# A change to a kernel

A Trainium2 kernel in Tile. Each change is traced through the code before it is run; then its result is given, and at the end why.

## The inputs

From the reference program:

~~~python
D_MODEL = 4096
BATCH = 1
SEQ = 256
DEPTH = 1
CHUNK = 64
GMLP_BLOCK = 128
GMLP_WIDTH = D_MODEL // 2
GMLP_GROUP_DIM = 128
GMLP_GROUPS = GMLP_WIDTH // GMLP_GROUP_DIM
DN_WIDTH = D_MODEL // 2
DN_HEAD_DIM = 128
DN_HEADS = DN_WIDTH // DN_HEAD_DIM
CONV_WIDTH = 4
NORM_EPS = 1e-6
IN_SIZES = (GMLP_WIDTH, GMLP_WIDTH, GMLP_WIDTH, 3 * DN_WIDTH, DN_WIDTH, DN_HEADS, DN_HEADS, D_MODEL, D_MODEL)
N_IN_COLS = 3 * GMLP_WIDTH + 4 * DN_WIDTH + 2 * DN_HEADS + 2 * D_MODEL
kernel_name = "hybrid_gmlp_gated_deltanet_trunk"
_first_inputs = setup_inputs
_narrow_inputs = setup_inputs
~~~

The reference program's inputs, by name, type and shape:

~~~text
x: float32 [1, 256, 4096]
norm_g: float32 [1, 4096]
w_in: float32 [1, 4096, 22560]
conv_w: float32 [1, 4, 6144]
a_log: float32 [1, 16]
dt_bias: float32 [1, 16]
dn_norm_g: float32 [1, 128]
ln_g: float32 [1, 2048]
ln_b: float32 [1, 2048]
w_s: float32 [1, 16, 128, 128]
b_s: float32 [1, 16, 128]
w_br_gmlp: float32 [1, 2048, 4096]
w_br_dn: float32 [1, 2048, 4096]
w_out: float32 [1, 4096, 4096]
final_g: float32 [4096]
~~~

## The kernel

This version passes the check below. Parts that the changes do not touch are left out, as marked.

~~~python
from contextlib import ExitStack
import numpy as np
import concourse.bass as bass
import concourse.tile as tile
from concourse import mybir
from concourse._compat import with_exitstack
F32 = mybir.dt.float32
F32R = mybir.dt.float32r
AF = mybir.ActivationFunctionType
ALU = mybir.AluOpType
AX = mybir.AxisListType
PSUM = bass.MemoryType.PSUM
DRAM = bass.MemoryType.DRAM
P = 128
S = 256
D = 4096
KT = D // P
W = D // 2
NC = 512
EPS = 1e-6
U0, V0, ZG0, Q0, K0, VV0, ZD0, BA0, GG0, GD0 = (
    0, 2048, 4096, 6144, 8192, 10240, 12288, 14336, 14368, 18464)
KPD = 2
LEAD = 3
BLK = 64
# ... lines 26 to 35 stand in the diff
    V, A, T, G = nc.vector, nc.scalar, nc.tensor, nc.gpsimd
    cst = ctx.enter_context(tc.tile_pool(name="cst", bufs=1))
    xtp = ctx.enter_context(tc.tile_pool(name="xtp", bufs=1))
    wp = ctx.enter_context(tc.tile_pool(name="wp", bufs=4))
    dr = ctx.enter_context(tc.tile_pool(name="dr", bufs=1, space=DRAM))
    pm = ctx.enter_context(tc.tile_pool(name="pm", bufs=6, space=PSUM))
    ps = ctx.enter_context(tc.tile_pool(name="ps", bufs=2, space=PSUM))
    def bank():
        return ps.tile([P, 512], F32, name="side")
    ng = cst.tile([P, KT], F32, name="ng")
# ... lines 46 to 48 left out
    wz = wp.tile([P, KPD, NC], F32R, name="wl")[:, 0]
    V.memset(wz.bitcast(F32), 0.0)
    wb = bank()
    for _ in range(WARM):
        T.matmul(wb, lhsT=wz[:, 0:P], rhs=wz, start=True, stop=True)
    xs = [xtp.tile([P, 2, 4, S], F32R, name=f"xs{k}") for k in range(KT // 4)]
# ... lines 55 to 60 left out
    rstd = cst.tile([P, 2], F32, name="rstd")
    dng = cst.tile([P, P], F32, name="dng")
    alog = cst.tile([P, 16], F32, name="alog")
    dtb = cst.tile([P, 16], F32, name="dtb")
# ... lines 65 to 73 left out
    sgs = [dr.tile([P, 2, NC], F32, name=f"sgs{c}") for c in range(16)]
    V.memset(ones, 1.0)
    V.memset(half, -0.5)
    def after(tiles, src):
        for x in tiles:
            G.tensor_copy(x, src[0:x.shape[0]])
    def rs(out, in_, n):
        G.tensor_tensor(out=out, in0=in_, in1=half[:, 0:n], op=ALU.pow)
    lanes = [[], []]
    wait = [0, 0]
    def step():
        for i, q in enumerate(lanes):
            if wait[i] > 0:
                wait[i] -= 1
                continue
            while q:
                try:
                    n = next(q[0])
                    wait[i] = (n or 1) - 1
                    break
                except StopIteration:
                    q.pop(0)
    def drain(only=None):
        while any(q for i, q in enumerate(lanes) if only is None or i in only):
            step()
    def done_by():
        drain()
    def heads(b):
        return b.rearrange("p (h e) -> p h e", h=4)
    def turn(dst, src, tmp):
        V.transpose(out=tmp, in_=src)
# ... lines 105 to 116 left out
    def fetch(job, k, apart=False):
        raw = wp.tile([P, KPD, NC], F32, name="raw", bufs=5)
        src = job.w[k * P:(k + KPD) * P, job.col:job.col + NC].rearrange("(k p) c -> p k c", p=P)
        if apart:
            for kk in range(KPD):
                nc.sync.dma_start(out=raw[:, kk], in_=src[:, kk])
        else:
            nc.sync.dma_start(out=raw, in_=src)
        return raw
    def split0(raw):
        h = wp.tile([P, KPD, NC], F32R, name="wh")
        l = wp.tile([P, KPD, NC], F32R, name="wl")
        r = xraw.pop(0)
        for kk in range(KPD):
            (V.tensor_copy if kk == 0 else A.copy)(h[:, kk], raw[:, kk])
            V.tensor_tensor(out=l[:, kk], in0=raw[:, kk], in1=h[:, kk].bitcast(F32), op=ALU.subtract)
            split_xk(r, kk, kk)
        return h, l
    def split(raw, end=False):
        pool, tag = (pd, "e") if end else (wp, "")
        h = pool.tile([P, KPD, NC], F32R, name="wh" + tag, bufs=TAIL if end else 4)
        l = pool.tile([P, KPD, NC], F32R, name="wl" + tag, bufs=TAIL if end else 4)
        A.copy(h, raw)
        V.tensor_tensor(out=l, in0=raw, in1=h.bitcast(F32), op=ALU.subtract)
        return h, l
    def mms(job, k, h, l, acc, ms=(0, 1)):
        for kk in range(KPD):
            a, r = job.src(k + kk)
            f, e = k + kk == 0, k + kk == job.nk - 1
            for m in ms:
                xh = a[:, 0, r, m * P:(m + 1) * P]
                xl = a[:, 1, r, m * P:(m + 1) * P]
# ... lines 149 to 198 stand in the diff
                nc.scalar.dma_start(out=xraw[i][:, 0], in_=src[:, 0])
                nc.sync.dma_start(out=xraw[i][:, 1], in_=src[:, 1])
            else:
                nc.sync.dma_start(out=xraw[i], in_=src)
    def split_x(i):
        if i < KT // KPD:
            r = xraw.pop(i)
            for kk in range(KPD):
                split_xk(r, kk, i * KPD + kk)
    def split_xk(r, kk, k):
        g = ng[:, k:k + 1]
        h, l = xs[k // 4][:, 0, k % 4], xs[k // 4][:, 1, k % 4]
# ... lines 211 to 229 stand in the diff
                yield
                A.activation(xt, xt, AF.Square, accum_out=st[:, m * 8 + c:m * 8 + c + 1])
        yield
        ss = cst.tile([P, 2], F32, name="ss")
        V.tensor_reduce(out=ss, in_=st.rearrange("p (m c) -> p m c", m=2), axis=AX.X, op=ALU.add)
        V.tensor_scalar(out=ss, in0=ss, scalar1=1.0 / D, scalar2=EPS, op0=ALU.mult, op1=ALU.add)
# ... lines 236 to 254 stand in the diff
        nc.sync.dma_start(out=dtb, in_=t["dt_bias"].partition_broadcast(P))
        yield 2
        nc.sync.dma_start(out=upr, in_=t["upr"])
        nc.sync.dma_start(out=low, in_=t["low"])
        G.memset(zz, 0.0)
        yield 4
        V.tensor_copy(lowr, low)
# ... lines 262 to 271 stand in the diff
                                 scale=rstd[:, m:m + 1], accum_out=vsum[:, m * 4 + c:m * 4 + c + 1])
                yield
                if c == 3:
                    yield from ln_gen()
# ... lines 276 to 281 stand in the diff
        V.tensor_scalar(out=mu, in0=mu, scalar1=1.0 / W, scalar2=None, op0=ALU.mult)
        for m in range(2):
            for c in range(4):
                v = vg[m][:, c * NC:(c + 1) * NC]
                V.tensor_scalar(out=v, in0=v, scalar1=mu[:, m:m + 1], scalar2=None, op0=ALU.subtract)
                j = pb.tile([P, NC], F32, name="xt", bufs=3)
                A.activation(j, v, AF.Square, accum_out=s2[:, m * 4 + c:m * 4 + c + 1])
                yield
        r = pb.tile([P, 2], F32, name="r")
        V.tensor_reduce(out=r, in_=s2.rearrange("p (m c) -> p m c", m=2), axis=AX.X, op=ALU.add)
        V.tensor_scalar(out=r, in0=r, scalar1=1.0 / W, scalar2=EPS, op0=ALU.mult, op1=ALU.add)
        r2 = pb.tile([P, 2], F32, name="r2")
        rs(r2, r, 2)
        yield 2
        for c in range(4):
            for m in range(2):
                v = vg[m][:, c * NC:(c + 1) * NC]
                V.scalar_tensor_tensor(out=v, in0=v, scalar=r2[:, m:m + 1],
                                       in1=lng[:, c * NC:(c + 1) * NC], op0=ALU.mult, op1=ALU.mult)
                V.tensor_tensor(out=v, in0=v, in1=lnb[:, c * NC:(c + 1) * NC], op=ALU.add)
                yield
# ... lines 303 to 308 stand in the diff
                for m in range(2):
                    A.activation(u[:, m], acc[m], AF.Gelu, scale=rstd[:, m:m + 1])
                yield
            lanes[0].append(gen())
        return f
# ... lines 314 to 319 stand in the diff
                yield
                u = gu.pop(c)
                for m in range(2):
                    V.tensor_tensor(out=z[:, m], in0=z[:, m], in1=u[:, m], op=ALU.mult)
                    b = bank()
                    for i in range(4):
                        g = c * 4 + i
                        T.matmul(b[:, i * P:(i + 1) * P], lhsT=wst[:, g], rhs=vg[m][:, g * P:(g + 1) * P],
                                 start=True, stop=True)
                    yield
                    for i in range(4):
                        g = c * 4 + i
                        o = z[:, m, i * P:(i + 1) * P]
                        V.scalar_tensor_tensor(out=o, in0=b[:, i * P:(i + 1) * P], scalar=bs[:, g:g + 1],
                                               in1=o, op0=ALU.add, op1=ALU.mult)
                    yield
                for m in range(2):
                    zm = heads(z[:, m])
                    yield from turn(zm, zm, pb.tile([P, 4, P], F32, name="yt", bufs=2))
                    nc.sync.dma_start(out=ygs[c][:, :, m * P:(m + 1) * P], in_=zm)
# ... lines 340 to 349 stand in the diff
        V.tensor_tensor(out=hl[:, 0:KT, 1], in0=w, in1=hl[:, 0:KT, 0].bitcast(F32), op=ALU.subtract)
        yield 2
        b = bank()
        for k in range(KT):
            T.matmul(b, lhsT=hl[:, k:k + 2].rearrange("p k e c -> p (k e c)"), rhs=xs[k // 4][:, :, k % 4],
# ... lines 355 to 361 stand in the diff
        for m in range(2):
            T.transpose(out=b[:, m * P:m * P + BLK], in_=bt[:, 0, m * P:(m + 1) * P], identity=ident[0:BLK, 0:BLK])
            T.transpose(out=b[:, m * P + BLK:(m + 1) * P], in_=bt[:, 1, m * P:(m + 1) * P],
# ... lines 365 to 395 stand in the diff
            V.tensor_scalar(out=p, in0=p, scalar1=1.0 / n, scalar2=None, op0=ALU.add)
        V.tensor_tensor(out=p, in0=p, in1=q, op=ALU.mult)
        V.scalar_tensor_tensor(out=p, in0=p, scalar=2.0, in1=zp, op0=ALU.mult, op1=ALU.add)
        for m in range(2):
            V.scalar_tensor_tensor(out=gl[:, m], in0=p[:, m], scalar=-1.0, in1=ea, op0=ALU.mult, op1=ALU.mult)
        yield
        V.tensor_copy(glh, gl)
        V.tensor_tensor(out=gll, in0=gl, in1=glh.bitcast(F32), op=ALU.subtract)
        b = bank()
        T.matmul(b[:, 0:16], lhsT=upr, rhs=gl[:, 1], start=True, stop=True)
        T.matmul(b[:, 16:32], lhsT=low, rhs=gl[:, 0], start=True, stop=True)
# ... lines 407 to 422 stand in the diff
        return a.unsqueeze(2).broadcast_to([P, 4, P])
    def done_conv(kind, g):
        c0 = {"q": 0, "k": W, "v": 2 * W}[kind] + g * NC
# ... lines 426 to 440 stand in the diff
                        nc.sync.dma_start(out=h, in_=pre[i:i + S].rearrange("(m p) c -> p m c", m=2))
                    yield 2
                    for m in range(2):
                        if i == 3:
                            V.tensor_tensor(out=x[:, m], in0=x[:, m], in1=cw, op=ALU.mult)
                        else:
                            V.tensor_tensor(out=h[:, m], in0=h[:, m], in1=cw, op=ALU.mult)
                            V.tensor_tensor(out=x[:, m], in0=x[:, m], in1=h[:, m], op=ALU.add)
                yield
                A.activation(x, x, AF.Silu)
                if kind == "v":
                    vtk[g] = x
                    return
                ss = pa.tile([P, 2, 4], F32, name="ss" + kind)
                for m in range(2):
                    sq = tmp2()
                    A.activation(sq, heads(x[:, m]), AF.Square)
                    V.tensor_reduce(out=ss[:, m], in_=sq, axis=AX.X, op=ALU.add)
                yield
                sf = ss.rearrange("p m h -> p (m h)")
                V.tensor_scalar(out=sf, in0=sf, scalar1=EPS, scalar2=None, op0=ALU.add)
                r = pa.tile([P, 2, 4], F32, name="r" + kind)
                rf = r.rearrange("p m h -> p (m h)")
                rs(rf, sf, 8)
# ... lines 465 to 471 stand in the diff
                if kind == "k":
                    ktk[g], kTs[g] = x, xT
                else:
                    qTs[g] = xT
                    lanes[1].append(dn_gen(g))
                yield
            lanes[0].append(gen())
        return f
    def done_zd(g):
        def f(acc):
            z = pa.tile([P, 2, 4, P], F32, name="zg", bufs=2)
            zgs[g] = z
            def gen():
                for m in range(2):
                    A.activation(z[:, m], acc[m].rearrange("p (h e) -> p h e", h=4), AF.Silu,
                                 scale=rstd[:, m:m + 1])
                yield
                V.tensor_tensor(out=z.rearrange("p m h e -> p (m h) e"), in0=z.rearrange("p m h e -> p (m h) e"),
                                in1=dng.unsqueeze(1).broadcast_to([P, 8, P]), op=ALU.mult)
                yield
            lanes[0].append(gen())
        return f
    def dn_gen(g):
        kT, qT, kt, vt = kTs.pop(g), qTs.pop(g), ktk.pop(g), vtk.pop(g)
# ... lines 496 to 499 left out
        for m in range(2):
            gh = pa.tile([P, 4, P], F32R, name="tmp2", bufs=4)
            gw = pa.tile([P, 4, P], F32R, name="tmp2", bufs=4)
# ... lines 503 to 530 left out
            nts.append(nt)
            ats.append(at)
        yield
        for m in range(2):
            for i in range(4):
                nc.sync.dma_start(
# ... lines 537 to 543 stand in the diff
        yield 2
        for c in range(4):
            nc.sync.dma_start(out=nl[c * SUB:(c + 1) * SUB], in_=nscr)
        yield 6
        done = 0.0
        for j in range(SUB - 1):
            n = SUB - 1 - j
            tv = tm[:, :, 0:n]
            V.tensor_tensor(out=tv, in0=xs[:, :, j:j + 1].broadcast_to([P, 8, n]),
                            in1=nl[:, j, j + 1:].unsqueeze(1).broadcast_to([P, 8, n]), op=ALU.mult)
            V.tensor_tensor(out=xs[:, :, j + 1:], in0=xs[:, :, j + 1:], in1=tv, op=ALU.subtract)
            done += 2 * (8 * n / 0.96 + 70)
            if done > (700 if lanes[0] else 1250):
# ... lines 557 to 564 stand in the diff
            nc.sync.dma_start(out=xscr[:, c * 8:(c + 1) * 8], in_=xs[c * SUB:(c + 1) * SUB])
        yield 3
        for m in range(2):
            for i in range(4):
                nc.sync.dma_start(
                    out=xts[m][i * SUB:(i + 1) * SUB, :, i * SUB:(i + 1) * SUB],
# ... lines 571 to 573 left out
        x0 = [tmp2() for _ in range(2)]
# ... lines 575 to 635 left out
        for m in range(2):
            v, xt, nt, at, o = heads(vt[:, m]), xts[m], nts[m], ats[m], os[m]
# ... lines 638 to 672 left out
        s2 = pa.tile([P, 2, 4], F32, name="s2")
# ... lines 674 to 678 left out
        V.tensor_scalar(out=s2, in0=s2, scalar1=1.0 / P, scalar2=EPS, op0=ALU.mult, op1=ALU.add)
        r = pa.tile([P, 2, 4], F32, name="r8")
        rs(r.rearrange("p m h -> p (m h)"), s2.rearrange("p m h -> p (m h)"), 8)
        yield
        zg = zgs.pop(g)
        for m in range(2):
            o = os[m]
            V.tensor_tensor(out=o, in0=o, in1=bc(r[:, m]), op=ALU.mult)
            V.tensor_tensor(out=o, in0=o, in1=zg[:, m], op=ALU.mult)
            yield
# ... lines 689 to 704 stand in the diff
    ys = {}
# ... lines 706 to 713 stand in the diff
                nc.sync.dma_start(out=yr, in_=(ygs + yds)[i])
                ys[i] = pc.tile([P, 2, 4, S], F32R, name=f"ys{i}")
                yield 2
                A.copy(ys[i][:, 0], yr)
                yield
                V.tensor_tensor(out=ys[i][:, 1], in0=yr, in1=ys[i][:, 0].bitcast(F32), op=ALU.subtract)
                yield
        lanes[1].append(gen())
    sig, part = {}, {}
    def before_br(i):
        def f():
            sig[i] = pc.tile([P, 2, NC], F32, name="sg", bufs=4)
            nc.sync.dma_start(out=sig[i], in_=sgs[i])
        return f
    def done_br(i):
        d, second = i // 2, i % 2
        def f(acc):
            s = sig.pop(i)
            def gen():
                for m in range(2):
                    V.tensor_tensor(out=s[:, m], in0=acc[m], in1=s[:, m], op=ALU.mult)
                if not second:
                    part[d] = s
                    yield
                    return
                q = part.pop(d)
                for m in range(2):
                    V.tensor_tensor(out=s[:, m], in0=s[:, m], in1=q[:, m], op=ALU.add)
                yield
                tt = pc.tile([P, 2, 4, P], F32, name="yr", bufs=1)
                for m in range(2):
                    sm, ms = heads(s[:, m]), slice(m * P, (m + 1) * P)
                    yield from turn(sm, sm, tt[:, m])
                    A.copy(xs[d][:, 0, :, ms], sm)
                    V.tensor_tensor(out=xs[d][:, 1, :, ms], in0=sm, in1=xs[d][:, 0, :, ms].bitcast(F32),
                                    op=ALU.subtract)
                    yield
            lanes[0].append(gen())
        return f
    phd = ExitStack()
    pd = None
    fin = {}
    def open_d():
# ... lines 757 to 763 stand in the diff
    xin = {}
    def before_out(c):
        def f():
            if c == 0:
                open_d()
            xin[c] = [pd.tile([P, NC], F32, name="xin", bufs=4) for _ in range(2)]
            for m in range(2):
                nc.sync.dma_start(out=xin[c][m], in_=t["x"][m * P:(m + 1) * P, c * NC:(c + 1) * NC])
            fin[c] = pd.tile([P, NC], F32, name="fg", bufs=2)
            nc.sync.dma_start(out=fin[c], in_=t["final_g"][c * NC:(c + 1) * NC].partition_broadcast(P))
        return f
    def done_out(c):
# ... lines 776 to 782 left out
        def f(acc, only=None):
            if only is not None:
                one(acc, only)
                store(only)
                return
            def gen():
                for m in range(2):
                    one(acc, m)
                yield
                if c == 6:
                    pre = fin["pre"]
                    V.tensor_reduce(out=pre, in_=fin["s"].rearrange("p (m c) -> p m c", m=2)[:, :, 0:7],
                                    axis=AX.X, op=ALU.add)
                    V.tensor_scalar(out=pre, in0=pre, scalar1=1.0 / D, scalar2=EPS, op0=ALU.mult, op1=ALU.add)
            lanes[0].append(gen())
        return f
    def store(m):
        ss = pd.tile([P, 1], F32, name="ssf", bufs=2)
        V.scalar_tensor_tensor(out=ss, in0=fin["s"][:, m * 8 + 7:m * 8 + 8], scalar=1.0 / D,
                               in1=fin["pre"][:, m:m + 1], op0=ALU.mult, op1=ALU.add)
        r = pd.tile([P, 1], F32, name="rf", bufs=2)
        rs(r, ss, 1)
        for i, (a, b) in enumerate(((0, 256), (256, 768), (768, 1280), (1280, 1792), (1792, 2304), (2304, 2816),
# ... lines 806 to 809 left out
            else:
                A.activation(o, o, AF.Copy, scale=r)
            nc.sync.dma_start(out=t["out"][m * P:(m + 1) * P, a:b], in_=o)
    def xsrc(k):
# ... lines 814 to 847 stand in the diff
    "xT": (D, S), "x": (S, D), "norm_g": (P, KT), "w_in": (D, 22560), "conv_w": (4, 3 * W),
    "a_log": (16,), "dt_bias": (16,), "dn_norm_g": (P,), "ln_g": (W,), "ln_b": (W,),
    "w_sT": (P, 16, P), "b_sT": (P, 16), "w_br_gmlp": (W, D), "w_br_dn": (W, D), "w_out": (D, D),
    "final_g": (D,), "ident": (P, P), "upr": (P, P), "low": (P, P), "delta": (P, 8, SUB),
}
def build():
    import concourse.bacc as bacc
    nc = bacc.Bacc("TRN2", target_bir_lowering=False, num_devices=1)
    aps = {n: nc.dram_tensor(n, s, F32, kind="ExternalInput").ap() for n, s in _SHAPES.items()}
    aps["out"] = nc.dram_tensor("out", (S, D), F32, kind="ExternalOutput").ap()
# ... lines 858 to 887 left out
~~~

## The check

Each version is built for the chip and then run in the instruction-level simulator with its race detector on. The run must end, and the outputs must be finite and agree with the reference within bounds. A version can fail by a data race, a semaphore race, a deadlock, NaN or inf, wrong values, a read of memory that it has not written, or a refusal by the build. The simulator fills memory that was never written with NaN and refuses most reads of bytes that still belong to an earlier tile. Tile gives a tile its slot at its first write; tiles of one tag take their slots in the order in which the code first writes them, while other ready work may be reordered; a deadlock over slots is found when the kernel is built. The race detector takes semaphore waits and drains, with what follows from them, as order. Queue order serves between TensorE's matmuls and transposes, except in the row-tile case below; on another engine it does not order a compute instruction's write after an earlier compute instruction's read, whatever the distance. It also counts as data races, when nothing orders them, two engines on one PSUM bank and 32-partition quadrant, reads included; two matmuls from different row tiles of one tiling mode into one bank and quadrant; and two Pool instructions in which different Q7 cores both read or both write the same 16 partitions, the cores being counted from each operand's start partition. A wait on an engine's compute instruction covers its earlier compute instructions. Most reads of SBUF or PSUM bytes last written under another tensor's name are refused, padding included.

## Change 1, to the kernel above

~~~diff
--- before.py
+++ after.py
@@ -26,10 +26,19 @@
 SUB = 32
 TAIL = 5
 WARM = 9
+SEVEN = (0, 2, 4, 6, 7, 9, 11, 12, 14)
 class Job:
     def __init__(self, w, col, nk, src, done, before=None):
         self.w, self.col, self.nk, self.src = w, col, nk, src
         self.done, self.before = done, before
+class Block:
+    def __init__(self, w, col, nk, src, forms, done, before=None):
+        self.w, self.col, self.nk, self.src, self.forms = w, col, nk, src, forms
+        self.done, self.before = done, before
+class Piece:
+    def __init__(self, job, k, kind, raws, first=False, last=False, retire=()):
+        self.job, self.k, self.kind, self.raws = job, k, kind, raws
+        self.first, self.last, self.retire = first, last, retire
 @with_exitstack
 def trunk(ctx, tc, t):
     nc = tc.nc
@@ -149,50 +158,161 @@
                 T.matmul(acc[m], lhsT=xh, rhs=h[:, kk], start=f, stop=False)
                 T.matmul(acc[m], lhsT=xh, rhs=l[:, kk], start=False, stop=False)
                 T.matmul(acc[m], lhsT=xl, rhs=h[:, kk], start=False, stop=e)
+    def block_acc():
+        acc = {n: pm.tile([P, 512], F32, name="acc") for n in ("P1", "P6", "P7", "P5", "P4", "P2")}
+        acc["P3"], acc["P8"] = bank(), bank()
+        return acc
+    def plain(job, k, m):
+        a, r = job.src(k)
+        return [a[:, i, r, m * P:(m + 1) * P] for i in range(2)]
+    def quad_mms(p, h, l, acc):
+        job, q = p.job, p.k // 2
+        sm = job.forms.get(q)
+        def form(i):
+            return [sm[:, e, i] for e in range(2)]
+        def x(m, kk):
+            return plain(job, p.k + kk, m)
+        work = {
+            "a": lambda: (("P1", x(0, 0), 0),),
+            "b": lambda: (("P6", form(1), 1), ("P5", form(0), 0)),
+            "d": lambda: (("P7", form(2), 0), ("P4", x(1, 1), 1)),
+            "c": lambda: (("P2", x(0, 1), 1), ("P3", form(3), 0)),
+            "n0": lambda: (("P8", x(1, 0), 0), ("P4", x(1, 0), 1), ("P2", x(0, 0), 1), ("P3", x(0, 0), 0)),
+            "n1": lambda: (("P8", x(1, 1), 0), ("P4", x(1, 1), 1), ("P2", x(0, 1), 1), ("P3", x(0, 1), 0)),
+        }[p.kind]()
+        for name, (xh, xl), i in work:
+            job.left[name] -= 1
+            f, e = name not in job.begun, job.left[name] == 0
+            job.begun.add(name)
+            T.matmul(acc[name], lhsT=xh, rhs=h[:, i], start=f, stop=False)
+            T.matmul(acc[name], lhsT=xh, rhs=l[:, i], start=False, stop=False)
+            T.matmul(acc[name], lhsT=xl, rhs=h[:, i], start=False, stop=e)
+    def block_pieces(job):
+        out = []
+        n = job.nk // 2
+        job.left, job.begun, job.tt = {}, set(), {}
+        for q in range(n):
+            kinds = "abdc" if q in job.forms else ("n0", "n1")
+            for j, kind in enumerate(kinds):
+                out.append(Piece(job, 2 * q, kind, [(job, 2 * q), (job, 2 * q + 1)],
+                                 q == 0 and j == 0, q == n - 1 and j == len(kinds) - 1,
+                                 {"c": [(job, 2 * q), (job, 2 * q + 1)], "n0": [(job, 2 * q)],
+                                  "n1": [(job, 2 * q + 1)]}.get(kind, [])))
+                for name in {"a": ("P1",), "b": ("P6", "P5"), "d": ("P7", "P4"), "c": ("P2", "P3")}.get(
+                        kind, ("P8", "P4", "P2", "P3")):
+                    job.left[name] = job.left.get(name, 0) + 1
+        return out
+    def cut(h, l, src):
+        A.copy(h, src)
+        V.tensor_tensor(out=l, in0=src, in1=h.bitcast(F32), op=ALU.subtract)
+    def quad_split(p, raw):
+        r0, r1 = raw
+        if p.kind == "a":
+            t12 = px.tile([P, 2, NC], F32, name="tt", bufs=3)
+            t34 = px.tile([P, 2, NC], F32, name="tt", bufs=3)
+            V.tensor_tensor(out=t12[:, 0], in0=r0[:, 0], in1=r0[:, 1], op=ALU.add)
+            V.tensor_tensor(out=t12[:, 1], in0=t12[:, 0], in1=r1[:, 0], op=ALU.subtract)
+            h = px.tile([P, 1, NC], F32R, name="s2", bufs=7)
+            l = px.tile([P, 1, NC], F32R, name="s2", bufs=7)
+            cut(h, l, r0[:, 1:2])
+            V.tensor_tensor(out=t34[:, 0], in0=r0[:, 1], in1=t12[:, 1], op=ALU.subtract)
+            V.tensor_tensor(out=t34[:, 1], in0=r1[:, 1], in1=t12[:, 1], op=ALU.subtract)
+            p.job.tt[p.k] = t12, t34
+            return h, l
+        h = wp.tile([P, KPD, NC], F32R, name="wh")
+        l = wp.tile([P, KPD, NC], F32R, name="wl")
+        cut(h, l, {"b": lambda: p.job.tt[p.k][0], "d": lambda: p.job.tt.pop(p.k)[1],
+                   "c": lambda: r1, "n0": lambda: r0, "n1": lambda: r1}[p.kind]())
+        return h, l
     def stream():
-        units = [(j, k) for j in jobs for k in range(0, j.nk, KPD)]
-        raws, sp, acc, late = {}, {}, None, []
-        for i in range(len(units) + LEAD):
-            if i == 0:
-                for n in range(4):
-                    raws[n] = fetch(*units[n], n == 0)
+        pieces = []
+        for j in jobs:
+            if isinstance(j, Block):
+                pieces += block_pieces(j)
+            else:
+                for k in range(0, j.nk, KPD):
+                    pieces.append(Piece(j, k, "std", [(j, k)], k == 0, k + KPD == j.nk, [(j, k)]))
+        order = []
+        for p in pieces:
+            order += [r for r in p.raws if r not in order[-2:]]
+        raws, home, sp, acc, late = {}, {}, {}, None, []
+        room = {"wp": 5, "x": 1}
+        state = dict(got=0, made=0, pairs=0, mm=0)
+        def get(upto):
+            while state["got"] < min(upto, len(order)):
+                n = state["got"]
+                j, k = order[n]
+                quad = isinstance(j, Block)
+                where = "wp" if room["wp"] else "x" if room["x"] and quad else None
+                if where is None:
+                    return
+                if n > 3:
                     first_x(n)
-            elif i + 3 < len(units):
-                first_x(i + 3)
-                raws[i + 3] = fetch(*units[i + 3])
-            if i < len(units):
-                if i == 0:
-                    sp[i] = split0(raws.pop(i))
+                room[where] -= 1
+                home[j, k] = where
+                if not quad:
+                    raws[j, k] = fetch(j, k, n == 0)
                 else:
-                    split_x(i)
-                    sp[i] = split(raws.pop(i), i >= len(units) - TAIL)
-            n = i - LEAD
-            if n >= 0:
-                j, k = units[n]
-                if k == 0:
-                    if j.before:
-                        j.before()
-                    acc = [pm.tile([P, 512], F32, name="acc") for _ in range(2)]
-                u = sp.pop(n)
-                if n < len(units) - TAIL:
-                    mms(j, k, *u, acc)
-                    if k + KPD == j.nk:
-                        j.done(acc)
-                    step()
-                else:
-                    drain()
-                    mms(j, k, *u, acc, (0,))
-                    late.append((k, u))
+                    raw = (wp if where == "wp" else px).tile([P, KPD, NC], F32, name="raw",
+                                                             bufs=5 if where == "wp" else 1)
+                    nc.sync.dma_start(out=raw, in_=j.w[k * P:(k + 1) * P, j.col:j.col + 2 * NC].rearrange(
+                        "p (c n) -> p c n", c=2))
+                    raws[j, k] = raw
+                if n < 4:
+                    first_x(n)
+                state["got"] += 1
+        def make():
+            p = pieces[state["made"]]
+            n = order.index(p.raws[-1])
+            get(n + (4 if p.kind == "std" else 5))
+            if state["made"] == 0:
+                sp[0] = split0(raws[p.raws[0]])
+            elif p.kind == "std":
+                split_x(state["made"])
+                sp[state["made"]] = split(raws[p.raws[0]], state["made"] >= len(pieces) - TAIL)
+            else:
+                sp[state["made"]] = quad_split(p, [raws.get(r) for r in p.raws])
+            for r in p.retire:
+                raws.pop(r)
+                room[home.pop(r)] += 1
+            state["made"] += 1
+            state["pairs"] += p.kind != "a"
+        for c, p in enumerate(pieces):
+            while state["made"] < len(pieces) and (
+                    state["pairs"] < LEAD + 1 or pieces[state["made"]].kind == "a") and state["made"] <= c + 5:
+                make()
+            j = p.job
+            if p.first:
+                if j.before:
+                    j.before()
+                acc = block_acc() if isinstance(j, Block) else [pm.tile([P, 512], F32, name="acc") for _ in range(2)]
+            u = sp.pop(c)
+            if isinstance(j, Block):
+                quad_mms(p, *u, acc)
+                j.done(acc, p)
+            elif c < len(pieces) - TAIL:
+                mms(j, p.k, *u, acc)
+                if p.last:
+                    j.done(acc)
+            else:
+                drain()
+                mms(j, p.k, *u, acc, (0,))
+                late.append((p.k, u))
+            state["pairs"] -= p.kind != "a"
+            state["mm"] += {"a": 3, "b": 6, "c": 6, "d": 6}.get(p.kind, 12)
+            if state["mm"] >= 12:
+                state["mm"] -= 12
+                step()
         j.done(acc, 0)
         for k, u in late:
             mms(j, k, *u, acc, (1,))
         j.done(acc, 1)
-    phb = ExitStack()
-    pb = phb.enter_context(tc.tile_pool(name="pb", bufs=1))
+    phx = ExitStack()
+    px = phx.enter_context(tc.tile_pool(name="px", bufs=1))
     xraw = {}
     def first_x(i):
         if i < KT // KPD:
-            xraw[i] = pb.tile([P, KPD, S], F32, name="xraw", bufs=4)
+            xraw[i] = px.tile([P, KPD, S], F32, name="s2", bufs=7)
             src = t["xT"][i * KPD * P:(i + 1) * KPD * P, :].rearrange("(k p) s -> p k s", p=P)
             if i == 0:
                 nc.scalar.dma_start(out=ng, in_=t["norm_g"])
@@ -211,19 +331,13 @@
         A.activation(h, r[:, kk], AF.Copy, scale=g)
         V.scalar_tensor_tensor(out=l, in0=r[:, kk], scalar=g, in1=h.bitcast(F32),
                                op0=ALU.mult, op1=ALU.subtract)
-    lng = pb.tile([P, W], F32, name="lng")
-    lnb = pb.tile([P, W], F32, name="lnb")
-    wst = pb.tile([P, 16, P], F32, name="wst")
-    bs = pb.tile([P, 16], F32, name="bs")
-    vg = [pb.tile([P, W], F32, name=f"vg{m}") for m in range(2)]
-    vsum = pb.tile([P, 8], F32, name="vsum")
-    st = pb.tile([P, 16], F32, name="st")
+    st = px.tile([P, 16], F32, name="st")
     def norm_gen():
         yield 12
         xend = xs[KT // 4 - 1][:, 1, 3, S - 1:S].bitcast(F32)
         for m in range(2):
             for c in range(8):
-                xt = pb.tile([P, NC], F32, name="xt", bufs=3)
+                xt = px.tile([P, NC], F32, name="s2", bufs=7)
                 if m == 0 and c < 3:
                     after([xt[:, 0:1]], xend)
                 nc.sync.dma_start(out=xt, in_=t["x"][m * P:(m + 1) * P, c * NC:(c + 1) * NC])
@@ -236,19 +350,11 @@
         rs(rstd, ss, 2)
         yield
     def const_gen():
-        yield 36
-        zz = pb.tile([3, NC], F32, name="zz")
-        after([lng[:, 0:1], lnb[:, 0:1], wst[:, 0, 0:1], bs[:, 0:1], dng[:, 0:1], alog[:, 0:1], dtb[:, 0:1],
+        yield 20
+        zz = px.tile([3, NC], F32, name="zz")
+        after([dng[:, 0:1], alog[:, 0:1], dtb[:, 0:1],
                ident[:, 0:1], upr[:, 0:1], low[:, 0:1], zz[:, 0:1]], rstd[:, 1:2])
         nc.sync.dma_start(out=ident, in_=t["ident"])
-        nc.sync.dma_start(out=lng, in_=t["ln_g"].partition_broadcast(P))
-        yield 2
-        nc.sync.dma_start(out=lnb, in_=t["ln_b"].partition_broadcast(P))
-        yield 2
-        nc.sync.dma_start(out=wst, in_=t["w_sT"])
-        yield 2
-        G.memset(wst[64:P, :, 0:64], 0.0)
-        nc.sync.dma_start(out=bs, in_=t["b_sT"])
         nc.sync.dma_start(out=dng, in_=t["dn_norm_g"].partition_broadcast(P))
         yield 2
         nc.sync.dma_start(out=alog, in_=t["a_log"].partition_broadcast(P))
@@ -262,10 +368,61 @@
         for p in pres.values():
             nc.sync.dma_start(out=p[0:3], in_=zz)
             yield
+    gforms = {q: px.tile([P, 2, 4, P], F32R, name=f"gf{q}") for q in SEVEN}
+    def sums(dst, a):
+        V.tensor_tensor(out=dst[:, 0], in0=a[:, 0, 1], in1=a[:, 1, 1], op=ALU.add)
+        V.tensor_tensor(out=dst[:, 2], in0=a[:, 0, 0], in1=a[:, 0, 1], op=ALU.subtract)
+        V.tensor_tensor(out=dst[:, 1], in0=dst[:, 0], in1=a[:, 0, 0], op=ALU.subtract)
+        V.tensor_tensor(out=dst[:, 3], in0=a[:, 1, 0], in1=dst[:, 1], op=ALU.subtract)
+    def forms_gen():
+        yield 15
+        for q in SEVEN:
+            x = xs[q // 2]
+            k0 = 2 * q % 4
+            a = px.tile([P, 2, 2, P], F32, name="s2", bufs=7)
+            f = px.tile([P, 4, P], F32, name="s2", bufs=7)
+            V.tensor_tensor(out=a.rearrange("p k m s -> p k (m s)"), in0=x[:, 0, k0:k0 + 2].bitcast(F32),
+                            in1=x[:, 1, k0:k0 + 2].bitcast(F32), op=ALU.add)
+            sums(f, a)
+            cut(gforms[q][:, 0], gforms[q][:, 1], f)
+            yield 2 if q % 4 else 1
     lanes[0].append(norm_gen())
     lanes[1].append(const_gen())
+    lanes[1].append(forms_gen())
+    phb, phv = ExitStack(), ExitStack()
+    pb = pv = None
+    late_ = {}
+    def open_v():
+        nonlocal pv
+        pv = phv.enter_context(tc.tile_pool(name="pv", bufs=1, side="right", reuse_waits="tile"))
+        late_["vg"] = [pv.tile([P, W], F32, name=f"vg{m}") for m in range(2)]
+        late_["vsum"] = pv.tile([P, 8], F32, name="vsum")
+    def open_b():
+        nonlocal pb
+        pha.close()
+        pb = phb.enter_context(tc.tile_pool(name="pb", bufs=1, reuse_waits="tile"))
+        lng, lnb = (pb.tile([P, W], F32, name=n) for n in ("lng", "lnb"))
+        wst, bs = pb.tile([P, 16, P], F32, name="wst"), pb.tile([P, 16], F32, name="bs")
+        late_.update(lng=lng, lnb=lnb, wst=wst, bs=bs)
+        nc.sync.dma_start(out=lng, in_=t["ln_g"].partition_broadcast(P))
+        yield 2
+        nc.sync.dma_start(out=lnb, in_=t["ln_b"].partition_broadcast(P))
+        yield 2
+        nc.sync.dma_start(out=wst, in_=t["w_sT"])
+        nc.sync.dma_start(out=bs, in_=t["b_sT"])
+        yield 2
+        G.memset(wst[64:P, :, 0:64], 0.0)
+        late_["open"] = True
+    def need_b():
+        while "open" not in late_:
+            step()
     def done_v(c):
         def f(acc):
+            if c == 0:
+                drain((0,))
+                phq.close()
+                open_v()
+            vg, vsum = late_["vg"], late_["vsum"]
             def gen():
                 for m in range(2):
                     A.activation(vg[m][:, c * NC:(c + 1) * NC], acc[m], AF.Gelu,
@@ -276,6 +433,9 @@
             lanes[0].append(gen())
         return f
     def ln_gen():
+        while "open" not in late_:
+            yield
+        vg, vsum, lng, lnb = (late_[n] for n in ("vg", "vsum", "lng", "lnb"))
         mu = pb.tile([P, 2], F32, name="mu")
         s2 = pb.tile([P, 8], F32, name="s2")
         V.tensor_reduce(out=mu, in_=vsum.rearrange("p (m c) -> p m c", m=2), axis=AX.X, op=ALU.add)
@@ -303,6 +463,7 @@
     gu = {}
     def done_u(c):
         def f(acc):
+            need_b()
             u = pb.tile([P, 2, NC], F32, name="gu", bufs=2)
             gu[c] = u
             def gen():
@@ -314,6 +475,7 @@
     def done_z(c):
         def f(acc):
             z = pb.tile([P, 2, NC], F32, name="zt", bufs=2)
+            vg, wst, bs = late_["vg"], late_["wst"], late_["bs"]
             def gen():
                 for m in range(2):
                     A.activation(z[:, m], acc[m], AF.Silu, scale=rstd[:, m:m + 1])
@@ -340,10 +502,10 @@
             lanes[0].append(gen())
         return f
     def ba_gen():
-        w = pb.tile([P, KT, 32], F32, name="gu", bufs=2)
+        w = pq.tile([P, KT, 32], F32, name="tok4", bufs=3)
         nc.sync.dma_start(out=w, in_=t["w_in"][:, BA0:BA0 + 32].rearrange("(k p) c -> p k c", p=P))
         yield 6
-        hl = pb.tile([P, KT + 1, 2, 32], F32R, name="bahl")
+        hl = pa.tile([P, KT + 1, 2, 32], F32R, name="big")
         V.memset(hl[:, KT].bitcast(F32), 0.0)
         A.copy(hl[:, 0:KT, 0], w)
         yield
@@ -355,7 +517,7 @@
                      start=k == 0, stop=k == KT - 1)
             if k % 4 == 3:
                 yield
-        bt = pb.tile([BLK, 2, S], F32, name="bt")
+        bt = pa.tile([BLK, 2, S], F32, name="tmp2", bufs=4)
         A.copy(bt, b[0:BLK].rearrange("p (e s) -> p e s", e=2))
         yield 2
         b = bank()
@@ -365,31 +527,31 @@
                         identity=ident[0:BLK, 0:BLK])
         yield
         bv = b[:, 0:S].rearrange("p (m c) -> p m c", m=2)
-        ba = pb.tile([P, 2, 32], F32, name="ba")
+        ba = pa.tile([P, 2, 32], F32, name="ba")
         A.copy(ba, bv[:, :, 32:64])
         V.tensor_tensor(out=ba, in0=ba, in1=bv[:, :, 64:96], op=ALU.add)
         V.tensor_tensor(out=ba, in0=ba, in1=bv[:, :, 0:32], op=ALU.add)
-        z = pb.tile([P, 2, 16], F32, name="z")
+        z = pa.tile([P, 2, 16], F32, name="z")
         for m in range(2):
             A.activation(beta[:, m], ba[:, m, 0:16], AF.Sigmoid, scale=rstd[:, m:m + 1])
             V.scalar_tensor_tensor(out=z[:, m], in0=ba[:, m, 16:32], scalar=rstd[:, m:m + 1],
                                    in1=dtb, op0=ALU.mult, op1=ALU.add)
         yield
-        zp = pb.tile([P, 2, 16], F32, name="zp")
+        zp = pa.tile([P, 2, 16], F32, name="zp")
         V.tensor_scalar(out=zp, in0=z, scalar1=0.0, scalar2=None, op0=ALU.max)
-        u = pb.tile([P, 2, 16], F32, name="u")
+        u = pa.tile([P, 2, 16], F32, name="u")
         V.scalar_tensor_tensor(out=u, in0=zp, scalar=-2.0, in1=z, op0=ALU.mult, op1=ALU.add)
         A.activation(u, u, AF.Exp)
-        ea = pb.tile([P, 16], F32, name="ea")
+        ea = pa.tile([P, 16], F32, name="ea")
         A.activation(ea, alog, AF.Exp)
         yield
-        q = pb.tile([P, 2, 16], F32, name="q")
+        q = pa.tile([P, 2, 16], F32, name="q")
         V.tensor_scalar(out=q, in0=u, scalar1=2.0, scalar2=None, op0=ALU.add)
         V.reciprocal(q, q)
         V.tensor_tensor(out=q, in0=q, in1=u, op=ALU.mult)
-        q2 = pb.tile([P, 2, 16], F32, name="q2")
+        q2 = pa.tile([P, 2, 16], F32, name="q2")
         V.tensor_tensor(out=q2, in0=q, in1=q, op=ALU.mult)
-        p = pb.tile([P, 2, 16], F32, name="p")
+        p = pa.tile([P, 2, 16], F32, name="p")
         V.tensor_scalar(out=p, in0=q2, scalar1=1.0 / 19, scalar2=1.0 / 17, op0=ALU.mult, op1=ALU.add)
         for n in (15, 13, 11, 9, 7, 5, 3, 1):
             V.tensor_tensor(out=p, in0=p, in1=q2, op=ALU.mult)
@@ -407,16 +569,19 @@
         A.activation(gam, b[:, 0:16], AF.Exp)
         A.activation(kdec, b[:, 16:32], AF.Exp)
         yield
-    pha = ExitStack()
-    pa = None
+    pha, phq = ExitStack(), ExitStack()
+    pa = pq = None
     def open_a():
-        nonlocal pa
+        nonlocal pa, pq
         done_by()
-        phb.close()
-        pa = pha.enter_context(tc.tile_pool(name="pa", bufs=1))
+        phx.close()
+        pa = pha.enter_context(tc.tile_pool(name="pa", bufs=1, reuse_waits="tile"))
+        pq = phq.enter_context(tc.tile_pool(name="pq", bufs=1, side="right", reuse_waits="tile"))
+        lanes[1].append(ba_gen())
+    dn_done = [0]
     kTs, qTs, ktk, vtk, zgs = {}, {}, {}, {}, {}
     def tok4():
-        return pa.tile([P, 2, NC], F32, name="tok4", bufs=4)
+        return pq.tile([P, 2, NC], F32, name="tok4", bufs=3)
     def tmp2():
         return pa.tile([P, 4, P], F32, name="tmp2", bufs=4)
     def bc(a):
@@ -426,15 +591,17 @@
         pre = pres[kind, g]
         def f(acc):
             def gen():
+                while dn_done[0] < g - 1:
+                    yield
                 x = (tok4() if kind == "q" else
-                     pa.tile([P, 2, NC], F32, name=kind + "tok", bufs=2 if kind == "v" else 1))
+                     pa.tile([P, 2, NC], F32, name=kind + "tok", bufs=2))
                 for m in range(2):
                     A.activation(x[:, m], acc[m], AF.Copy, scale=rstd[:, m:m + 1])
                 yield
                 nc.sync.dma_start(out=pre[3:].rearrange("(m p) c -> p m c", m=2), in_=x)
                 yield
                 for i in (3, 0, 1, 2):
-                    cw = pa.tile([P, NC], F32, name="cw", bufs=2)
+                    cw = pq.tile([P, NC], F32, name="cw", bufs=2)
                     nc.sync.dma_start(out=cw, in_=t["conv_w"][i, c0:c0 + NC].partition_broadcast(P))
                     if i < 3:
                         h = tok4()
@@ -465,7 +632,7 @@
                 if kind == "q":
                     G.tensor_scalar(out=rf, in0=rf, scalar1=float(P) ** -0.5, scalar2=None, op0=ALU.mult)
                 yield 2
-                xT = pa.tile([P, 4, S], F32, name=kind + "T")
+                xT = pa.tile([P, 4, S], F32, name=kind + "T", bufs=2)
                 for m in range(2):
                     V.tensor_tensor(out=heads(x[:, m]), in0=heads(x[:, m]), in1=bc(r[:, m]), op=ALU.mult)
                     yield from turn(xT[:, :, m * P:(m + 1) * P], heads(x[:, m]), tmp2())
@@ -537,7 +704,7 @@
                     out=nscr.rearrange("(m i h) a b -> m i a h b", m=2, i=4)[m, i],
                     in_=nts[m][i * SUB:(i + 1) * SUB, :, i * SUB:(i + 1) * SUB])
             yield
-        nl = pa.tile([P, SUB, SUB], F32, name="nl")
+        nl = pa.tile([P, SUB, SUB], F32, name="big")
         xs = pa.tile([P, 8, SUB], F32, name="xs")
         tm = pa.tile([P, 8, SUB], F32, name="tm")
         nc.sync.dma_start(out=xs, in_=t["delta"])
@@ -557,8 +724,8 @@
                 done = 0.0
                 yield
         xscr = dr.tile([32, SUB, SUB], F32, name="xscr", bufs=2)
-        big = pa.tile([P, 6, 4, P], F32, name="big")
-        xts, os, w, st_ = [big[:, 0], big[:, 1]], [big[:, 2], big[:, 3]], big[:, 4], big[:, 5]
+        big = pa.tile([P, 4, 4, P], F32, name="big")
+        xts, os, w, st_ = [big[:, 0], big[:, 1]], [heads(vt[:, m]) for m in range(2)], big[:, 2], big[:, 3]
         G.memset(big[:, 0:2], 0.0)
         yield 2
         for c in range(4):
@@ -689,16 +856,50 @@
         for m in range(2):
             yield from turn(os[m], os[m], tmp2())
             nc.sync.dma_start(out=yds[g][:, :, m * P:(m + 1) * P], in_=os[m])
+        dn_done[0] = g + 1
+        if g == 3:
+            yield from open_b()
     def done_gate(i):
         def f(acc):
             z = (pc.tile([P, 2, NC], F32, name="sg", bufs=4) if pc else
-                 tok4())
+                 pb.tile([P, 2, NC], F32, name="gu", bufs=2) if pb else px.tile([P, 2, NC], F32, name="sg", bufs=3))
             def gen():
                 for m in range(2):
                     A.activation(z[:, m], acc[m], AF.Sigmoid, scale=rstd[:, m:m + 1])
                 yield
                 nc.sync.dma_start(out=sgs[i], in_=z)
             lanes[0].append(gen())
+        return f
+    def sums_out(acc, p, z):
+        job = p.job
+        z0, z1 = z
+        for need, do in (
+                ("P1", lambda: A.copy(z1[:, 0], acc["P1"])),
+                ("P6", lambda: V.tensor_tensor(out=z0[:, 0], in0=acc["P6"], in1=z1[:, 0], op=ALU.add)),
+                ("P7", lambda: V.tensor_tensor(out=z1[:, 1], in0=z0[:, 0], in1=acc["P7"], op=ALU.subtract)),
+                ("P5", lambda: V.tensor_tensor(out=z0[:, 0], in0=acc["P5"], in1=z0[:, 0], op=ALU.subtract)),
+                ("P5", lambda: V.tensor_tensor(out=z0[:, 1], in0=acc["P5"], in1=z1[:, 1], op=ALU.subtract)),
+                ("P4", lambda: V.tensor_tensor(out=z1[:, 1], in0=acc["P4"], in1=z1[:, 1], op=ALU.add)),
+                ("P2", lambda: V.tensor_tensor(out=z1[:, 0], in0=acc["P2"], in1=z1[:, 0], op=ALU.add)),
+                ("P3", lambda: V.tensor_tensor(out=z0[:, 0], in0=acc["P3"], in1=z0[:, 0], op=ALU.add)),
+                ("P8", lambda: V.tensor_tensor(out=z0[:, 1], in0=acc["P8"], in1=z0[:, 1], op=ALU.add))):
+            while job.left[need]:
+                yield
+            do()
+    def done_gates(i0):
+        def f(acc, p):
+            job = p.job
+            if p.first:
+                job.z = [px.tile([P, 2, NC], F32, name="sg", bufs=3) for _ in range(2)]
+                job.out = sums_out(acc, p, job.z)
+            if next(job.out, "end") == "end":
+                def gen():
+                    for c in range(2):
+                        for m in range(2):
+                            A.activation(job.z[c][:, m], job.z[c][:, m], AF.Sigmoid, scale=rstd[:, m:m + 1])
+                        yield
+                        nc.sync.dma_start(out=sgs[i0 + 2 * c], in_=job.z[c])
+                lanes[0].append(gen())
         return f
     phc = ExitStack()
     pc = None
@@ -706,8 +907,9 @@
     def open_c():
         nonlocal pc
         done_by()
-        pha.close()
-        pc = phc.enter_context(tc.tile_pool(name="pc", bufs=1))
+        phv.close()
+        phb.close()
+        pc = phc.enter_context(tc.tile_pool(name="pc", bufs=1, reuse_waits="tile"))
         def gen():
             for i in range(8):
                 yr = pc.tile([P, 4, S], F32, name="yr", bufs=1)
@@ -757,7 +959,7 @@
         nonlocal pd
         done_by()
         phc.close()
-        pd = phd.enter_context(tc.tile_pool(name="pd", bufs=1))
+        pd = phd.enter_context(tc.tile_pool(name="pd", bufs=1, reuse_waits="tile"))
         fin["o"] = [pd.tile([P, D], F32, name=f"fo{m}") for m in range(2)]
         fin["s"] = pd.tile([P, 16], F32, name="fs")
         fin["pre"] = pd.tile([P, 2], F32, name="pre")
@@ -814,34 +1016,33 @@
         return xs[k // 4], k % 4
     win = t["w_in"]
     jobs = []
+    gcol = (GG0, GD0)
+    for i in (0, 2):
+        jobs.append(Job(win, GG0 + i // 2 * NC, KT, xsrc, done_gate(i)))
+    for i in (1, 4, 5, 8, 9, 12):
+        jobs.append(Block(win, gcol[i % 2] + i // 2 * NC, KT, xsrc, gforms, done_gates(i)))
+    for g in range(4):
+        jobs.append(Job(win, VV0 + g * NC, KT, xsrc, done_conv("v", g)))
+        jobs.append(Job(win, K0 + g * NC, KT, xsrc, done_conv("k", g)))
+        jobs.append(Job(win, Q0 + g * NC, KT, xsrc, done_conv("q", g)))
+        jobs.append(Job(win, ZD0 + g * NC, KT, xsrc, done_zd(g)))
+    def first_a(acc, f=jobs[8].done):
+        open_a()
+        f(acc)
+    jobs[8].done = first_a
     for c in range(4):
         jobs.append(Job(win, V0 + c * NC, KT, xsrc, done_v(c)))
     for c in range(4):
         jobs.append(Job(win, U0 + c * NC, KT, xsrc, done_u(c)))
         jobs.append(Job(win, ZG0 + c * NC, KT, xsrc, done_z(c)))
-    for g in range(4):
-        jobs.append(Job(win, VV0 + g * NC, KT, xsrc, done_conv("v", g)))
-        jobs.append(Job(win, K0 + g * NC, KT, xsrc, done_conv("k", g)))
-        jobs.append(Job(win, Q0 + g * NC, KT, xsrc, done_conv("q", g)))
-        jobs.append(Job(win, ZD0 + g * NC, KT, xsrc, done_zd(g)))
-        for i in range(g * 3, 16 if g == 3 else g * 3 + 3):
-            d, second = i // 2, i % 2
-            jobs.append(Job(win, (GD0 if second else GG0) + d * NC, KT, xsrc, done_gate(i),
-                            open_c if i == 14 else None))
+    for i in (13, 15):
+        jobs.append(Job(win, GD0 + i // 2 * NC, KT, xsrc, done_gate(i), open_c if i == 15 else None))
     for i in range(16):
         d, second = i // 2, i % 2
         jobs.append(Job(t["w_br_dn"] if second else t["w_br_gmlp"], d * NC, KT // 2,
                         (lambda k, s=second * 4: (ys[s + k // 4], k % 4)), done_br(i), before_br(i)))
     for c in range(8):
         jobs.append(Job(t["w_out"], c * NC, KT, xsrc, done_out(c), before_out(c)))
-    def start_ba(acc, f=jobs[10].done):
-        f(acc)
-        lanes[1].append(ba_gen())
-    jobs[10].done = start_ba
-    def first_a(acc, f=jobs[12].done):
-        open_a()
-        f(acc)
-    jobs[12].done = first_a
     stream()
     phd.close()
 _SHAPES = {
~~~

### Trace

1. Hunks in order.
- Line 26: adds `SEVEN` (nine quads), `Block`, `Piece`.
- Line 149: `block_acc` (six `pm` banks and both `side` banks), `quad_mms`, `block_pieces`, `quad_split` (tags `tt`, `s2`, `wh`, `wl`), and a rewritten `stream()` with `get`/`make`; `xraw` moves to `px` tag `s2`, bufs 7.
- Line 211: `st` and `xt` move to `px`; the `lng`, `lnb`, `wst`, `bs`, `vg` tiles go.
- Line 236: `const_gen` starts with `yield 20` instead of `yield 36`, with fewer loads.
- Line 262: `gforms`, `sums`, `forms_gen`, lane appends, `open_v`, `open_b`, `need_b`.
- Lines 262 to 314: `done_v`, `ln_gen` and `done_z` take tiles from `late_`, and `done_u` calls `need_b`.
- Lines 340 to 407: `ba_gen` moves to `pa`/`pq`, and `open_a` changes.
- Lines 426 to 557: conv and DeltaNet tiles get new pools and bufs; `os` becomes views of `vt`.
- Lines 689 to 757: `dn_done`, `open_b` at g 3, gate output, `sums_out`, `done_gates`, pool closings.
- Line 814: the new job order.

2. Is the seven-product algebra right? Write A for x with (m, k) and b for w with (k, column). `sums` gives S1=A10+A11, S2=S1-A00, S3=A00-A10, S4=A01-S2. `quad_split` gives t12=(b00+b01, T2=b00+b01-b10) and t34=(b01-T2, b11-T2).
- `z1[:,0]` = P1+P2 = A00·b01+A01·b11.
- U2 = P1+P6 = (A10+A11)T2 - A00·b00 + A00·b10. U2-P7 = A10·b01+A11·T2, and P4 completes it to A10·b01+A11·b11.
- P5-U2+P3 = A00·b00+A01·b10.
- P5-(U2-P7) = A10·b00+A11·b10.

All four outputs are right. The `n0`/`n1` products go to P8, P4, P2 and P3, which are the last additions of their outputs. This closes.

3. Do the accumulation flags hold? `job.left` counts each name per piece, and `begun` gives one start per name. P3 and P8 sit in separate banks. P1 ends at quad 14. The last `n1` (quad 15) brings P4, P2, P3 and P8 to 0, so `sums_out` ends exactly on the last piece. This closes.

4. Does the raw bookkeeping lose a tile? `room` is 5+1. Piece `a` wants its pair and four more, which is six. Piece `n1` uses `raws.get`, so the retired r0 is None and unused. The reads of a retired raw are issued before its room returns. This closes.

5. How fast does `step()` run? A std piece adds 12 to `state["mm"]`, so there is one step per std piece. Jobs 0 and 1 are `Job`s with KT=32 and KPD=2, so 16 pieces each: pieces 0 to 31, steps 1 to 32. Piece 32 is the first Block's `a` for quad 0, and piece 33 is its `b`. Piece 32 adds 3 and makes no step. No `before` or `drain` comes between them: `done_gate` only appends to lane 0, and these pieces are far from `TAIL`.

6. When does `norm_gen` write `rstd`? Step 1 takes `yield 12`, so wait is 11 and the generator resumes at step 13. At c=12 four pairs are ahead, so `split_x(15)` was already issued and `xend` is written. Sixteen chunks with one yield each put chunk 0 at step 13 and chunk 15 at step 28. Step 29 runs the last Square and yields. Step 30 is the earliest for `ss` and `rs(rstd, ss, 2)`.

7. When does `const_gen` read `rstd`? It heads lane 1: `lanes[1].append(const_gen())` comes before `lanes[1].append(forms_gen())`. Step 1 takes `yield 20`, so wait is 19 and it resumes at step 21. There it runs `after([dng[:, 0:1], ...], rstd[:, 1:2])`, a `G.tensor_copy` whose source is `rstd[:, 1:2]`. Within a step lane 0 runs first, but at step 21 lane 0 is at chunk 8. The only printed writer is the `rs(rstd, ...)` of step 30. With the former `yield 36` this read was at step 37, after the write. Now it comes nine steps before it in the code, so no dependency on that write can be drawn. Some left-out lines stand near the tile's creation; a write there is not shown.

8. When does `forms_gen` write `gforms`? `step()` advances only `q[0]` of a lane, so `forms_gen` starts when `const_gen` is exhausted. `const_gen` runs at step 21 (yield 2), 23 (yield 2), 25 (yield 4) and 29, then yields once per entry of `pres`. The entries' creation is left out, but `done_conv` looks up `pres[kind, g]` for q, k, v and g 0 to 3, so at least twelve exist. It therefore ends at step 41 or later. `forms_gen` then takes `yield 15` and writes `gforms[0]` no earlier than step 56. Even with no `pres` entries it would be later than step 40.

9. When is `gforms[0]` read? Piece 33, kind `b`, runs `("P6", form(1), 1), ("P5", form(0), 0)` with `sm = job.forms.get(0)`, which is `gforms[0]`. Only 32 steps have run by then. Six matmuls take `lhsT` from a tile that nothing has written; `cut(gforms[q][:, 0], ...)` is its only writer. The left-out lines cannot supply it, because `gforms` is created in this hunk. With this lane order the read is early on every schedule: the trace order itself has the read first, so no semaphore is made for it. Quad 2's forms are missed the same way, at its piece `b`.

10. Could the `s2` tag deadlock first? Seven 2 KiB slots serve `xraw`, `xt`, the `a` halves and the forms' temporaries. `xraw` holds at most four and is gone by c=12. Each `xt` is released after its Square, and the `a` pair after P1's matmuls. A user waits for a later first write of the tag only within a pair (`f` is written from `a`, `l` from `h`), and seven slots hold a pair. This closes.

11. Later places, briefly. The first `open_a` drains the lanes before `phx.close()`, and `px` tiles have no later printed user. The side banks are held by P3 and P8 during blocks, but no lane generator calls `bank()` until `ba_gen`, which `open_a` appends. `big` shrinks to four parts and `os` uses `vt` heads. The lines that would settle whether `vt` is still read once `os` is written (638 to 672) are left out.

12. Weighing. The algebra, flags and raw accounting hold. Two reads precede their first write in program order: `rstd[:, 1:2]` at step 21 against its write at step 30, and `gforms[0]` at piece 33 against step 56 at the earliest. The first to be met is the Pool copy of `rstd`. The second does not depend on any unseen line. Both would give reads of never-written memory, refused before any value comparison. NaN further on would be only a consequence. The forecast is a failure by an unwritten read.

Verdict before the run: it reads memory that it has not written, or goes out of bounds (chance of passing: 3 in 100).

### Result

The version read memory that it had not written, or went out of bounds.

~~~text
RuntimeError: Attempt to read data for sbuf tensor rstd_102 (id: 23) accessed memory that's uninitialized
~~~

## Trying a fix

Step 7 found this fault: the refused `rstd_102` is `rstd`, read by `const_gen` at step 21 before its write at step 30. Step 9 found the hidden twin in `gforms`. Both follow from lane 1's order, the first together with the short `yield 20`, so `forms_gen` is now to head that lane.

~~~diff
--- before.py
+++ after.py
@@ -388,6 +388,6 @@
             yield 2 if q % 4 else 1
     lanes[0].append(norm_gen())
+    lanes[1].append(forms_gen())
     lanes[1].append(const_gen())
-    lanes[1].append(forms_gen())
     phb, phv = ExitStack(), ExitStack()
     pb = pv = None
~~~

`forms_gen` now resumes at step 16, when all of `xs` is split, writes `gforms[0]` there and `gforms[14]` at step 29, before piece 33. `const_gen` starts at step 31 and reads `rstd` at step 51, after step 30. Space is unchanged. The forms now alternate with `xt` over seven `s2` slots, but only `a` waits for a later tile, its own `f`, and seven slots hold both. Later pool reuse and left-out DeltaNet lines remain the risk, so passing is likely. Chance of passing: 84 in 100.

The patched version read memory that it had not written, or went out of bounds.

~~~text
RuntimeError: Attempt to read data for sbuf tensor ys7_16795 (id: 2929) accessed memory that's potentially conflicting with
  - vg0_11953 (line 398, id: 2175)
~~~

### A second try, on top of the first

The first fault is gone; another that it hid now shows. `ys7_16795` (id 2929) was read on bytes still belonging to `vg0_11953` (id 2175, line 398): `ys[7]` was unwritten. The change puts `open_c` at gate 15. Counting steps from that job, `gen` copies `ys[i]` at step 4i+3 and subtracts at 4i+4, so `ys[7]` gets steps 31 and 32. Gate 15 takes 16 pieces and branch job 0 takes 8; job 1 reads `ys[7]` at k=12, its piece 6, after only 30 steps. The reads precede both writes in the code. Formerly gates 14 and 15 gave 32 steps before the branches. The repair has to restore that lead; opening at gate 13, the first of two remaining gate jobs, does so and keeps the load spacing.

~~~diff
--- before.py
+++ after.py
@@ -1037,5 +1037,5 @@
         jobs.append(Job(win, ZG0 + c * NC, KT, xsrc, done_z(c)))
     for i in (13, 15):
-        jobs.append(Job(win, GD0 + i // 2 * NC, KT, xsrc, done_gate(i), open_c if i == 15 else None))
+        jobs.append(Job(win, GD0 + i // 2 * NC, KT, xsrc, done_gate(i), open_c if i == 13 else None))
     for i in range(16):
         d, second = i // 2, i % 2
~~~

All eight `ys` tiles are written by step 32, before the first branch piece, and `ys[7]` is read only at piece 46. The `done_by` in `open_c` drains the last `done_z` work before `phv` and `phb` close, and gate 13 then takes one of four `sg` slots in `pc`. Tile sizes are unchanged, so space should hold. The simulator had already reached the branch products; a race or a fault in the output stage remains possible. Chance of passing: 88 in 100.

The patched version passed the check.

The pass bears out both causes: `const_gen` at the head of lane 1 with its short `yield 20`, and `open_c` with only one gate job before the branches. The patches cure the faults, since writes now come before reads. Given up: the lanes drain and `phv` and `phb` close one gate job earlier, so the lane work left from the last `done_z` is all issued ahead of gate 13's matmuls and no longer between them. No run tested the second edit without the first, and the patched version was not run on a chip.

## Why change 1 failed

The deciding rule, from the check, is that memory must be written before it is read. Tile can order a read only after a write that the code has already issued. `yield 36` protected the read of `rstd`, and two gate jobs after `open_c` protected `ys`.

A second rule decides the other fault: a pool tile that takes over old bytes owns their contents only once it has written them.

On a chip the `rstd` read alone does no damage by the code: the stale values seed first columns that the loads, or `G.memset(zz, 0.0)`, overwrite. The same version's unwritten `gforms` would corrupt products there (not run).

The trace in hindsight. The forecast was right, and step 7 decided it. Steps 5 to 9 recount; the `gforms` fault was not reached by the run, and the patched version lacks it. The result settles step 7's doubt about a left-out write of `rstd`. Step 8's figure of 56 rests on the unprinted size of `pres`; with no entries the write would come at step 44, still after the 32 steps run at piece 33. Step 11 left the `vt` reads open, and passed over `open_c` at `i == 15`, which the first try's run then showed to be a fault of its own.

To carry over. When generators are reordered, their `yield` delays shortened, or the job that opens a pool is moved, count for each lane, with its queue order, the step of every read of a shared tile against the step of its first write, ordering-only copies included.
